# A change to a kernel

A Trainium2 kernel in raw Bass. Each change is traced through the code before it is run; then its result is given, and at the end why.

## The inputs

From the reference program:

~~~python
D_MODEL = 1024
BATCH = 1
SEQ = 512
DEPTH = 1
CHUNK = 64
D_MIX = D_MODEL
HEAD_DIM = 64
ATT_WIDTH = 3 * D_MIX // 8
ATT_HEADS = ATT_WIDTH // HEAD_DIM
ATT_PAST_CHUNKS = 8
ATT_BAND = (ATT_PAST_CHUNKS + 1) * CHUNK
REL_CLIP = 128
ML_WIDTH = 3 * D_MIX // 8
ML_HEADS = ML_WIDTH // HEAD_DIM
CONV_WIDTH = 4
GLA_WIDTH = D_MIX - ATT_WIDTH - ML_WIDTH
GLA_HEADS = 4
GLA_DV = GLA_WIDTH // GLA_HEADS
GLA_DK = GLA_DV // 2
GLA_KW = GLA_HEADS * GLA_DK
GLA_RANK = 16
GLA_TAU = 16.0
IN_SPLITS = (ATT_WIDTH, ATT_WIDTH, ATT_WIDTH, ATT_WIDTH,
             ML_WIDTH, ML_WIDTH, ML_WIDTH, ML_WIDTH, ML_HEADS, ML_HEADS, ML_WIDTH,
             GLA_KW, GLA_KW, GLA_WIDTH, GLA_RANK, GLA_WIDTH)
D_IN = sum(IN_SPLITS)
EPS = 1e-6
NEG = -1e30
MLA_HEADS = 8
QK_NOPE_DIM = 64
QK_ROPE_DIM = 32
QK_HEAD_DIM = QK_NOPE_DIM + QK_ROPE_DIM
V_HEAD_DIM = 64
Q_LORA_RANK = 256
KV_LORA_RANK = 128
ROPE_THETA = 10000.0
Q_BLOCK = 128
MLA_OUT = MLA_HEADS * V_HEAD_DIM
RWKV_HEADS = 8
def setup_inputs(seed=0):
    out = dict(first_inputs(seed))
    for name, value in second_inputs(seed + 1).items():
        if name != "x":
            out[name + "_2"] = value
    return out
def setup_inputs(seed=0):
    import zlib
    import numpy as np
    out = dict(_drawn_inputs(seed))
    spreads = {}
    factors = {'b_alpha': 2.772,
     'rel_bias': 7.004,
     'q_norm_g_2': 3.966,
     'kv_norm_g_2': 3.301,
     'mla_out_g_2': 4.472,
     'rwkv_w2_2': 8.0,
     'rwkv_a0_2': 4.002,
     'rwkv_a2_2': 4.034,
     'rwkv_k_k_2': 8.0,
     'rwkv_k_a_2': 5.991,
     'rwkv_gn_g_2': 6.605,
     'rwkv_gn_b_2': 7.302,
     'router_b_2': 3.964,
     'exp_b1_2': 8.0,
     'exp_b2_2': 6.427,
     'ln2_g_2': 2.809,
     'ln2_b_2': 2.863}
    for name, (base, spread) in spreads.items():
        noise = np.random.default_rng([zlib.crc32(name.encode()), seed]).standard_normal(out[name].shape)
        drawn = base * np.exp(spread * noise) if base else spread * noise
        out[name] = __import__('jax').numpy.asarray(drawn.astype(out[name].dtype))
    for name, factor in factors.items():
        out[name] = (out[name] * factor).astype(out[name].dtype)
    return out
~~~

## The kernel

This version passes the check below. Parts that the changes do not touch are left out, as marked.

~~~python
import math
from contextlib import ExitStack
import concourse.bass as bass
import concourse.mybir as mybir
import numpy as np
ALU = mybir.AluOpType
ACT = mybir.ActivationFunctionType
AX = mybir.AxisListType
F32 = mybir.dt.float32
BF16 = mybir.dt.bfloat16
F32R = mybir.dt.float32r
I32 = mybir.dt.int32
U32 = mybir.dt.uint32
P = 128
SEQ = 512
D = 1024
TT = SEQ // P
DT = D // P
NEG = -1e30
CHUNK = 64
HD = 64
# ... lines 22 to 35 left out
QL, KVL, ROPE, NOPE, VD = 256, 128, 32, 64, 64
QK = NOPE + ROPE
NH = 8
MLA_IN = QL + KVL + ROPE
RW = 512
RH = 8
RP = RH // 2
# ... lines 43 to 63 left out
        self.sem = nc.alloc_semaphore(name=name)
        self.step = step
        self.base = 0
# ... lines 67 to 72 left out
        self.sem = nc.alloc_semaphore(name=name)
# ... lines 74 to 82 left out
        self.banks = ctx.enter_context(nc.psum_tensor("banks", [P, NBANK, 512], F32))
        self.far = ExitStack()
        self.x = ctx.enter_context(nc.sbuf_tensor("x_tokens", [P, TT, D], F32))
        self.ident = ctx.enter_context(nc.sbuf_tensor("ident", [P, P], F32))
# ... lines 87 to 148 left out
        for place, piece in (beside[who] if beside else ()):
# ... lines 150 to 279 left out
def mixers(c, A, mod, b1_parts, unused_rows, y, vec, rows_in):
    nc = c.nc
    H = MH
    signals = []
    def own(name, step=1):
        signals.append(Signal(nc, "mix_" + name, step))
        return signals[-1]
# ... lines 287 to 311 left out
    NA = len(att_units)
# ... lines 313 to 335 left out
    squares, roots, inverses, normed = (own("sums_of_squares"), own("roots"), own("inverse_roots"),
                                        own("rows_normalised"))
# ... lines 338 to 359 left out
    with ExitStack() as ctx:
        def sb(name, shape, dt=F32):
            return ctx.enter_context(nc.sbuf_tensor(name, shape, dt))
# ... lines 363 to 395 left out
        g_col, stat = sb("norm_col", [P, DT]), sb("mix_stat", [P, 2, TT])
        diff, into, outof, carry = (sb(name, [P, TT]) for name in ("gla_diff", "gla_into", "gla_outof", "gla_carry"))
        top, total, rinv = sb("att_top", [P, NA]), sb("att_total", [P, NA]), sb("att_rinv", [P, NA])
# ... lines 399 to 412 left out
        with nc.Block("mixers") as block:
# ... lines 414 to 696 left out
            def _(act):
# ... lines 698 to 807 left out
                for m in range(stop_at):
# ... lines 809 to 847 left out
                    if m == first[8] + 4:
                        nc.scalar.activation(mo[:], mo[:], ACT.Sigmoid).then_inc(gates_made.sem, 1)
# ... lines 850 to 858 left out
            def _(dve):
# ... lines 860 to 941 left out
                def gla_mask(t):
# ... lines 943 to 945 left out
                    v.tensor_tensor(at[:, t % 2, :].rearrange("p (h s) -> p h s", h=GH),
                                    c.banks[:, 4 + t % 2, :].rearrange("p (h s) -> p h s", h=GH),
                                    c.upper[:].unsqueeze(1).broadcast_to([P, GH, P]), ALU.mult).then_inc(gs_masked.sem, 1)
# ... lines 949 to 978 left out
                def att_mask(i):
# ... lines 980 to 986 left out
                    v.tensor_tensor_reduce(out=s_a[:, i % 3, 0:w], in0=c.banks[:, 4 + i % 2, 0:w], in1=bias[:, h % 2, SEQ - w:SEQ],
                                           scale=-1.0, scalar=3.0e38, op0=ALU.add, op1=ALU.min,
                                           accum_out=top[:, i:i + 1]).then_inc(as_max.sem, 1)
                def att_finish(i):
# ... lines 991 to 995 left out
                    place = y[:, t, h * HD:(h + 1) * HD]
# ... lines 997 to 1028 left out
                for t in range(TT + 1):
                    if t >= 1:
                        dve.wait_ge(roots.sem, t)
                        v.reciprocal(stat[:, 1, t - 1:t], stat[:, 1, t - 1:t]).then_inc(inverses.sem, 1)
# ... lines 1033 to 1037 left out
                    v.tensor_scalar(stat[:, 0, t:t + 1], stat[:, 0, t:t + 1], 1.0 / D, RMS_EPS, ALU.mult, ALU.add).then_inc(squares.sem, 1)
# ... lines 1039 to 1110 left out
def spread(v, n):
    return v.unsqueeze(1).broadcast_to([P, n, v.shape[-1]])
def joined(c, name, weights, h, vec, before, after, done_with):
# ... lines 1114 to 1116 left out
    def own(signal, step=1):
        signals.append(Signal(nc, name + "_" + signal, step))
        return signals[-1]
# ... lines 1120 to 1125 left out
    products, taken, weighted, squared = own("products"), own("products_taken"), own("rows_weighted"), own("rows_squared")
# ... lines 1127 to 1136 left out
    wide, made_in = (h, c.x) if entering else (c.x, h)
    with ExitStack() as ctx:
        def sb(what, shape, dt=F32):
            return ctx.enter_context(nc.sbuf_tensor(name + "_" + what, shape, dt))
# ... lines 1141 to 1145 left out
        spare = after["lat"][:].rearrange("p t n -> p (t n)")[:, 0:D] if entering else sb("spare_row", [P, D])[:]
        junk = spare
        with nc.Block(name) as block:
# ... lines 1149 to 1186 left out
            def _(pe):
# ... lines 1188 to 1191 left out
                def project(t):
                    for n in range(2):
                        bank = c.banks[:, 2 * (t % 2) + n, :]
                        if t >= 2:
                            pe.wait_ge(taken.sem, 2 * (t - 2) + n + 1)
# ... lines 1197 to 1257 left out
            def _(act):
# ... lines 1259 to 1267 left out
                def square(t, n):
                    act.wait_ge(taken.sem, 2 * t + n + 1)
                    if t >= 1:
                        act.wait_ge(squared.sem, 2 * t + n - 1)
                    nc.scalar.activation(junk[:, half(n)], c.x[:, t, half(n)], ACT.Square,
                                         accum_out=ms[:, t, n:n + 1]).then_inc(squared.sem, 1)
# ... lines 1274 to 1281 left out
                def root(t):
                    act.wait_ge(variances.sem, t + 1)
                    nc.scalar.activation(s_col[:, t:t + 1], s_col[:, t:t + 1], ACT.Sqrt).then_inc(roots.sem, 1)
# ... lines 1285 to 1302 left out
                if entering:
                    act.wait_ge(squared.sem, 2 * TT)
# ... lines 1305 to 1311 left out
            def _(dve):
# ... lines 1313 to 1331 left out
                def take(t, n):
# ... lines 1333 to 1337 left out
                    if entering:
                        v.tensor_tensor(c.x[:, t, cols], c.x[:, t, cols], bank, ALU.add).then_inc(taken.sem, 1)
                        dve.wait_ge(taken.sem, 2 * t + n + 1)
                        v.tensor_tensor(h[:, t, cols], c.x[:, t, cols], front[:, cols], ALU.mult).then_inc(weighted.sem, 1)
                    else:
                        v.tensor_tensor(h[:, t, cols], bank, front[:, cols], ALU.mult).then_inc(taken.sem, 1)
                        dve.wait_ge(taken.sem, 2 * t + n + 1)
# ... lines 1345 to 1348 left out
                def variance(t, last):
                    c.dve(dve, last)
                    c.dve(dve, v.bn_aggr(mv[:, t, :], stats[:, t, :, :].rearrange("p a b -> p (a b)")))
                    if entering:
                        dve.wait_ge(squared.sem, 2 * t + 2)
# ... lines 1354 to 1377 left out
                def keep_x(t):
# ... lines 1379 to 1382 left out
                    scaled(c.x, wide, t, slice(0, D), shift).then_inc(kept.sem, 1)
# ... lines 1384 to 1405 left out
def hybrid_then_moe(nc, A, out):
    with ExitStack() as ctx:
        c = Core(nc, ctx)
        sums = nc.dram_tensor("token_sums", [SEQ + CAP, D], F32).ap()
# ... lines 1410 to 1416 left out
        with ExitStack() as entry:
# ... lines 1418 to 1422 left out
            lat = late.enter_context(nc.sbuf_tensor("latents", [P, TT, MLA_IN], F32, side="right"))
# ... lines 1424 to 1427 left out
        raw = raw_free.enter_context(nc.sbuf_tensor("rwkv_raw", [P, RWKV_IN // P * SEQ], F32))
        small = rwkv_small(nc, raw_free)
# ... lines 1430 to 1451 left out
def second_projection(c, A, hT, lat, raw, qT, kT, v_tok, flat, small, later, done_with):
    nc = c.nc
    signals = []
    def own(signal, step=1):
        signals.append(Signal(nc, "second_" + signal, step))
        return signals[-1]
# ... lines 1458 to 1468 left out
    sums, roots, normed = own("latent_sums"), own("latent_roots"), own("latents_normed")
    angles, sines, spreads, rotated, arranged = (own("angles"), own("sines"), own("tables_spread"), own("key_rotated"),
                                                 own("rope_weights_arranged"))
    ones_made, squares = own("head_ones_made"), own("key_squares")
    stream, by_act, by_dve, cos_parts = own("stream"), own("taken_by_act"), own("taken_by_dve"), own("query_parts")
    uses = ([("latent", 2, "act", -1), ("latent", 0, "act", -1), ("latent", 1, "dve", -1)] +
            [("value", t, ("act", "dve")[t % 2], 3 + 2 * t) for t in range(TT)] +
            [("key", i, ("dve", "act")[i % 2], 11 + 2 * i) for i in range(4)] +
# ... lines 1477 to 1483 stand in the diff
    for _, _, who, _ in uses:
# ... lines 1485 to 1490 left out
    uq_nope, uq_rope, uk, uv, latT = w(2, NH * NOPE), w(2, NH, ROPE), w(NH * NOPE), w(NH * VD), w(3, SEQ)
    SCALE = QK ** -0.5
    half = ROPE // 2
    with ExitStack() as ctx:
        def sb(what, shape, dt=F32):
            return ctx.enter_context(nc.sbuf_tensor("second_" + what, shape, dt))
# ... lines 1497 to 1499 left out
        gcol, stat = sb("latent_g", [P, 3]), sb("latent_stat", [P, 2, 2, TT])
# ... lines 1501 to 1505 left out
        krot, r4 = sb("k_rotated", [P, TT, ROPE]), sb("rope_parts", [P, 4, TT, half])
# ... lines 1507 to 1513 stand in the diff
        pair = lambda i: slice(2 * i * NOPE, (2 * i + 2) * NOPE)
        with nc.Block("second_projection") as block:
            @block.sync
            def _(sp):
# ... lines 1518 to 1528 left out
                for k in range(2):
                    sp.dma_start(uq_nope[:, k, :].rearrange("p (h d) -> p h d", h=NH), uq_dram[:, k, :, 0:NOPE]).then_inc(up_in.sem, 16)
# ... lines 1531 to 1534 left out
            def _(pool):
# ... lines 1536 to 1541 left out
                pool.dma_start(mu[:], column(A["rwkv_mu_2"].rearrange("a n -> (a n)"), tiles), **slow).then_inc(mu_in.sem, 16)
                nc.gpsimd.memset(p[:, :, 0:1], 0.0).then_inc(cleared.sem, 1)
# ... lines 1544 to 1552 stand in the diff
                    if b == 0:
                        pe.wait_ge(lo_ready.sem, n + 1)
# ... lines 1555 to 1567 left out
                def give(u):
                    what, i, _, _ = uses[u]
# ... lines 1570 to 1573 left out
                    if what == "latent":
                        pe.wait_ge(normed.sem, 1)
# ... lines 1576 to 1584 left out
                    elif what in ("sine", "cosine"):
                        pe.wait_ge(spreads.sem, 1)
                        for t in range(TT):
                            last = nc.tensor.transpose(bank[:, tile(t)], spread_out[:, int(what == "cosine"), t, :], c.ident[:])
# ... lines 1589 to 1595 left out
                    elif what in ("turn_a", "turn_b"):
                        pe.wait_ge(arranged.sem, 1)
                        for k in range(2):
# ... lines 1599 to 1610 stand in the diff
                            last = nc.tensor.transpose(bank[0:ROPE, tile(t)], krot[:, t, :], c.ident[:])
                    last.then_inc(stream.sem, 1)
                for u, use in enumerate(uses):
                    if use[3] < 0:
                        give(u)
                for m in range(end):
                    quarter(*quarters[m])
# ... lines 1618 to 1624 stand in the diff
            @block.scalar
            def _(act):
# ... lines 1627 to 1638 left out
                def previous(i, b):
                    f = feature[i]
                    act.wait_ge(products.sem, i + 1)
                    nc.scalar.activation(p[:, f, 1:SEQ], c.banks[:, b, 0:SEQ - 1], ACT.Copy,
                                         scale=mu[:, f:f + 1]).then_inc(mixed_in.sem, 1)
# ... lines 1644 to 1646 left out
                def square(f):
# ... lines 1648 to 1650 left out
                    nc.scalar.activation(squared[f], p[:, RP + f, :], ACT.Square,
                                         scale=small["cols"][:, 2, f:f + 1]).then_inc(squares.sem, 1)
                def arrange():
                    act.wait_ge(up_in.sem, 16 * 6)
                    for k in range(2):
                        for kind in range(2):
                            for e in range(2):
                                src = uq_rope[:, k, :, (e + kind) % 2:ROPE:2]
                                last = nc.scalar.activation(swapped[:, k, kind, :, e, :], src, ACT.Copy,
                                                            scale=-SCALE if kind == 1 and e == 0 else SCALE)
                    last.then_inc(arranged.sem, 1)
                def take(u):
                    what, i, _, _ = uses[u]
                    bank = bank_of(u)
                    act.wait_ge(stream.sem, u + 1)
                    if what == "latent":
                        if u == 0:
                            act.wait_ge(gain_in.sem, 32)
                        last = nc.scalar.activation(latT[:, i, :], bank, ACT.Copy, scale=gcol[:, i:i + 1])
                    elif what == "value":
                        last = nc.scalar.activation(v_tok[:, i, :], bank, ACT.Copy)
# ... lines 1672 to 1679 stand in the diff
                    else:
                        dst = kT if what == "key" else qT
                        for j in range(2):
                            last = nc.scalar.activation(dst[0:NOPE, 2 * i + j, :], bank[j * NOPE:(j + 1) * NOPE, :], ACT.Copy,
                                                        scale=1.0 if what == "key" else SCALE)
                    last.then_inc(by_act.sem, 1)
                act.wait_ge(sums.sem, 1)
                nc.scalar.activation(stat[:, 1], stat[:, 0], ACT.Sqrt).then_inc(roots.sem, 1)
                high(0)
                high(1)
                for u, use in enumerate(uses):
                    if use[3] < 0 and use[2] == "act":
# ... lines 1692 to 1712 left out
            def _(dve):
# ... lines 1714 to 1790 left out
                for t in range(TT):
                    last = v.tensor_tensor_reduce(out=table[:, 0, tile(t)], in0=lat[:, t, QL:QL + KVL], in1=lat[:, t, QL:QL + KVL],
                                                  scale=1.0, scalar=0.0, op0=ALU.mult, op1=ALU.add,
                                                  accum_out=stat[:, 0, 1, t:t + 1])
                c.dve(dve, last)
                v.tensor_scalar(stat[:, 0, 0, :], stat[:, 0, 0, :], 1.0 / QL, RMS_EPS, ALU.mult, ALU.add)
                v.tensor_scalar(stat[:, 0, 1, :], stat[:, 0, 1, :], 1.0 / KVL, RMS_EPS, ALU.mult, ALU.add).then_inc(sums.sem, 1)
# ... lines 1798 to 1802 left out
                last.then_inc(normed.sem, 1)
# ... lines 1804 to 1810 left out
                for m in range(end + 1):
# ... lines 1812 to 1823 left out
                    for u, use in enumerate(uses):
                        if use[3] + 1 == m and use[3] >= 0 and use[2] == "dve":
                            take(u)
    return [s.sem for s in signals]
def rwkv_small(nc, ctx):
    def sb(name, shape):
# ... lines 1830 to 1836 stand in the diff
    flat = lambda name: A[name].rearrange("a n -> (a n)")
    cols, wa2 = small["cols"], small["wa2"]
    loads = [(wa2[0:LORA_D, :], A["rwkv_w2_2"].rearrange("a k n -> (a k) n")),
             (wa2[LORA_D:P, :], A["rwkv_a2_2"].rearrange("a k n -> (a k) n")),
             (small["g2"][:], A["rwkv_g2_2"].rearrange("a k n -> (a k) n")),
             (small["out_g"][:], over_partitions(flat("mla_out_g_2"), NH * VD)),
             (cols[:, 4, :], column(A["rwkv_r_k_2"].rearrange("a h d -> (a h d)"), RP))]
    loads += [(cols[:, i, :], column(flat(name), RP))
              for i, name in enumerate(("rwkv_w0_2", "rwkv_a0_2", "rwkv_k_k_2", "rwkv_k_a_2"))]
    assert len(loads) == SMALL_LOADS
    return loads
def rwkv_kept(flat):
    w = Carve(flat)
    return dict(ar=w(RP, TT, 2, P), bT=w(RP, SEQ), kT=w(RP, SEQ), inverse=w(TT, RH, P))
def attend_and_prepare(c, raw, qT, kT, v_tok, mix, small, kept, done_with):
    nc = c.nc
    signals = []
    def own(name, step=1):
        signals.append(Signal(nc, "prepare_" + name, step))
        return signals[-1]
    MID = P // 2 - 1
    p = raw[:].rearrange("p (f s) -> p f s", f=RWKV_IN // P)
# ... lines 1859 to 1874 stand in the diff
    tile = lambda t: slice(t * P, (t + 1) * P)
    by_tile = lambda x: x.rearrange("p (t s) -> p t s", t=TT)
# ... lines 1877 to 1887 stand in the diff
    with ExitStack() as ctx:
        def sb(name, shape, **at):
            return ctx.enter_context(nc.sbuf_tensor(name, shape, F32, **at))
# ... lines 1891 to 1893 left out
        top, total, rinv = (sb("attention_" + x, [P, n]) for x in ("top", "total", "rinv"))
        mask = sb("causal_bias", [P, SEQ])
        with nc.Block("attend_and_prepare") as block:
            @block.gpsimd
            def _(pool):
                g = nc.gpsimd
                nc.clear_and_free_semaphores(done_with)
# ... lines 1901 to 1917 stand in the diff
                                                 into[:, f, :].unsqueeze(2).broadcast_to([P, TT, P]), ALU.subtract))
                    g.tensor_tensor(e[:, f, :], F[:, f, :], e[:, f, :], ALU.subtract).then_inc(exponents.sem, 1)
                for f in range(RP):
                    pool.wait_ge(mixes.sem, f + 1)
                    pool.wait_ge(normed.sem, f + 1)
                    g.tensor_tensor(k[:, f, :], k[:, f, :], key_mix[:, f, :], ALU.mult).then_inc(keys_ready.sem, 1)
                    g.tensor_tensor(bT[:, f, :], kk[:, f, :], a[:, f, :], ALU.mult).then_inc(ka_ready.sem, 1)
                for f in range(RP):
                    pool.wait_ge(ar_in.sem, f + 1)
                    g.tensor_tensor(ar[:, f, :, 1, :], by_tile(r[:, f, :]), ar[:, f, :, 1, :], ALU.mult)
                for f in range(RP):
                    pool.wait_ge(F_in.sem, f + 1)
                    g.tensor_tensor(kT_w[:, f, :], k[:, f, :], F[:, f, :], ALU.mult)
            @block.tensor
            def _(pe):
# ... lines 1933 to 1938 left out
                def turn(i):
# ... lines 1940 to 1943 left out
                    for b in range(t + 1):
                        last = nc.tensor.transpose(c.banks[:, 2 + i % 2, tile(b)], s[:, i % 3, tile(b)], c.ident[:])
                    last.then_inc(turned_p.sem, 1)
                def out(i):
                    h, t = units[i]
                    pe.wait_ge(copied_p.sem, i + 1)
                    g = i // NH
                    if h == 0 and g >= 2:
                        pe.wait_ge(taken.sem, g - 1)
                    for b in range(t + 1):
                        last = nc.tensor.matmul(c.banks[:, 4 + g % 2, h * VD:(h + 1) * VD], pT[:, i % 2, tile(b)],
                                                v_tok[:, b, h * VD:(h + 1) * VD], start=(b == 0), stop=(b == t))
                    last.then_inc(out_ready.sem, 1)
                def lora_products(f):
                    if f >= 2:
                        pe.wait_ge(rates_in.sem, f - 1)
# ... lines 1960 to 1990 stand in the diff
                spread_inverses(1)
                for i in range(2, n + 3):
                    if i in (6, 7):
# ... lines 1994 to 2002 stand in the diff
                        turn(i - 2)
                    if i >= 3:
                        out(i - 3)
                for _ in range(IDLE_PRODUCTS):
                    nc.tensor.matmul(c.banks[:, 0, :], c.ident[:], v_tok[:, 0, :], start=True, stop=True)
            @block.scalar
            def _(act):
# ... lines 2010 to 2015 left out
                def exp(i):
                    w = (units[i][1] + 1) * P
                    act.wait_ge(masked.sem, i + 1)
                    nc.scalar.activation(s[:, i % 3, 0:w], s[:, i % 3, 0:w], ACT.Exp, scale=-1.0, bias=top[:, i:i + 1],
                                         accum_out=total[:, i:i + 1]).then_inc(probs.sem, 1)
                def growing(f):
                    if f == 0:
                        act.wait_ge(spread.sem, RP)
                    act.wait_ge(exponents.sem, f + 1)
                    nc.scalar.activation(e[:, f, :], e[:, f, :], ACT.Exp, scale=DECAY).then_inc(e_in.sem, 1)
                    nc.scalar.activation(ar[:, f, :, 1, :], by_tile(F[:, f, :]), ACT.Exp, scale=DECAY).then_inc(ar_in.sem, 1)
                def shrinking(f):
                    act.wait_ge(ar_in.sem, f + 1)
                    nc.scalar.activation(F[:, f, :], F[:, f, :], ACT.Exp, scale=-DECAY).then_inc(F_in.sem, 1)
                for f in range(RP):
                    act.wait_ge(lora_ready.sem, f + 1)
                    nc.scalar.activation(e[:, f, :], lora_bank(f, 0), ACT.Sigmoid, bias=w0[:, f:f + 1]).then_inc(decays_in.sem, 1)
                    nc.scalar.activation(a[:, f, :], lora_bank(f, 1), ACT.Sigmoid, bias=a0[:, f:f + 1]).then_inc(rates_in.sem, 1)
                for i in range(n + 2):
                    if i >= 2:
# ... lines 2036 to 2046 stand in the diff
            def _(dve):
                v = nc.vector
                def hide(i):
                    w = (units[i][1] + 1) * P
                    if i == 0:
                        dve.wait_ge(mask_ready.sem, 1)
# ... lines 2053 to 2055 left out
                    v.tensor_tensor_reduce(out=s[:, i % 3, 0:w], in0=c.banks[:, i % 2, 0:w], in1=mask[:, SEQ - w:SEQ], scale=-1.0,
                                           scalar=3.0e38, op0=ALU.add, op1=ALU.min,
                                           accum_out=top[:, i:i + 1]).then_inc(masked.sem, 1)
                def take(g):
                    t = order[g]
                    of_tile = slice(g * NH, (g + 1) * NH)
                    dve.wait_ge(probs.sem, (g + 1) * NH)
# ... lines 2063 to 2076 stand in the diff
                        last = v.tensor_tensor_scan(F[:, f, tile(t)], c.ones[:], e[:, f, tile(t)], 0.0, ALU.mult, ALU.add)
                    c.dve(dve, last)
                    F_t = by_tile(F[:, f, :])
                    v.tensor_copy(into[:, f, :], F_t[:, :, MID])
                    v.tensor_tensor(outof[:, f, :], F_t[:, :, P - 1], F_t[:, :, MID], ALU.subtract).then_inc(scanned.sem, 1)
                    dve.wait_ge(rates_in.sem, f + 1)
                    v.tensor_scalar(key_mix[:, f, :], a[:, f, :], k_a[:, f:f + 1], omka[:, f:f + 1], ALU.mult, ALU.add).then_inc(mixes.sem, 1)
# ... lines 2084 to 2092 stand in the diff
                                           op0=ALU.mult, op1=ALU.mult).then_inc(normed.sem, 1)
                def bonus_of(f):
# ... lines 2095 to 2100 stand in the diff
                    dve.wait_ge(e_in.sem, f + 1)
                    v.scalar_tensor_tensor(out=ar[:, f, :, 0, :], in0=by_tile(kk[:, f, :]), scalar=-1.0, in1=by_tile(e[:, f, :]),
                                           op0=ALU.mult, op1=ALU.mult)
                def scale_b(f):
                    dve.wait_ge(ka_ready.sem, f + 1)
                    dve.wait_ge(F_in.sem, f + 1)
                    v.tensor_tensor(bT[:, f, :], bT[:, f, :], F[:, f, :], ALU.mult)
                invert_norms()
                v.tensor_scalar(omka, k_a, -1.0, 1.0, ALU.mult, ALU.add)
# ... lines 2110 to 2116 stand in the diff
                hide(3)
                cumulate(3)
                for i in range(4, n):
# ... lines 2120 to 2134 stand in the diff
    c.loaded.passed(SMALL_LOADS)
    return [signal.sem for signal in signals]
def rwkv(c, A, raw, mix, small, kept, flat):
# ... lines 2138 to 2140 left out
    with ExitStack() as ctx:
        tok = ctx.enter_context(nc.sbuf_tensor("rwkv_tok", [P, 3, TT, RW], F32))
        v_tok, b_tok, k_tok = tok[:, 0], tok[:, 1], tok[:, 2]
        free = Carve(raw[:, 0:3 * RP * SEQ])
        o_tok = free(TT, RW)
        rows = lambda name: over_partitions(A[name].rearrange("a n -> (a n)"), RW)
        gate = dict(inputs=gate_in, weights=small["g2"], bonus=small["bonus"], gains=(rows("rwkv_gn_g_2"), rows("rwkv_gn_b_2")),
                    places=(small["wa2"][:], p[:, 3 * RP, :]))
        latent = dict(rows=lambda t: mix[:, t, 0:NH * VD], sums=small["stat"][:, 0, :], roots=small["stat"][:, 1, :],
                      gains=small["out_g"][:])
        return rwkv_core(c, kept["ar"], kept["bT"], kept["kT"], v, kept["inverse"], v_tok, b_tok, k_tok, small["into"], small["outof"],
                         small["bd"], mix[:, :, D - RW:D], o_tok, free, Carve(flat), gate, latent)
def rwkv_core(c, ar, bT, kT, vT, inverse, v_tok, b_tok, k_tok, into, outof, bd, o_part, m0v, free, work, gate, latent):
    nc = c.nc
    signals = []
    def own(name, step=1):
        signals.append(Signal(nc, "rwkv_" + name, step))
        return signals[-1]
# ... lines 2159 to 2163 left out
    scale = Carve(staged.rearrange("p a h s -> p (a h s)"))
    scale_next, rhs = scale(TT - 1, RP, P), scale(RW)
    state = free(TT - 1, RP, P)
    B, S = 4, 32
# ... lines 2168 to 2195 left out
    with ExitStack() as ctx:
        NB = ctx.enter_context(nc.sbuf_tensor("block_rows", [P, S, S], F32))
        XTB = ctx.enter_context(nc.sbuf_tensor("block_inverse_T", [P, S, S], F32))
# ... lines 2199 to 2203 left out
        s_head, r_head = ctx.enter_context(nc.sbuf_tensor("head_sums", [P, TT, RH], F32)), ctx.enter_context(
            nc.sbuf_tensor("head_roots", [P, TT, RH], F32))
        y = NB[:].rearrange("p a b -> p (a b)").rearrange("p (r h s) -> p r h s", r=2, h=4)
        u = XTB[:].rearrange("p a b -> p (a b)").rearrange("p (r n) -> p r n", r=2)
        with nc.Block("rwkv_core") as block:
# ... lines 2209 to 2231 left out
            def _(pool):
                c.pool(pool, nc.gpsimd.memset(above[:], 1.0))
                view = above[:].rearrange("p (a s) -> p a s", a=B)
                nc.gpsimd.affine_select(out=view, in_=view, compare_op=ALU.is_ge, fill=0.0, base=-1,
                                        pattern=[[S, B], [0, S]], channel_multiplier=-1).then_inc(c.masks.sem, 1)
# ... lines 2237 to 2242 left out
                for t in range(TT - 1):
# ... lines 2244 to 2246 left out
                    nc.gpsimd.tensor_tensor(scale_next[:, t], scale_next[:, t], along(into, t + 1), ALU.mult).then_inc(scales.sem, 1)
# ... lines 2248 to 2256 left out
                for t in range(TT):
                    place, root = latent["rows"](t), latent["roots"][:, t:t + 1].broadcast_to([P, NH * VD])
# ... lines 2259 to 2416 left out
            def _(act):
# ... lines 2418 to 2429 left out
                nc.scalar.activation(latent["roots"], latent["sums"], ACT.Sqrt).then_inc(latent_roots.sem, 1)
# ... lines 2431 to 2434 left out
                def root(t, heads=slice(0, RH), more=0):
                    act.wait_ge(variances.sem, t + 1 + more)
                    nc.scalar.activation(r_head[:, t, heads], s_head[:, t, heads], ACT.Sqrt).then_inc(roots.sem, 1)
# ... lines 2438 to 2476 left out
            def _(dve):
                last_rows = latent["rows"](TT - 1)
                c.dve(dve, nc.vector.tensor_tensor_reduce(out=X0.rearrange("p t h s -> p (t h s)")[:, 0:NH * VD], in0=last_rows,
                                                          in1=last_rows, scale=1.0, scalar=0.0, op0=ALU.mult, op1=ALU.add,
                                                          accum_out=latent["sums"][:, TT - 1:TT]))
# ... lines 2482 to 2502 left out
                for i in range(S - 1):
                    n, m = i + 1, S - 1 - i
                    product = tmp[:, 0:n * m].rearrange("p (a b) -> p a b", a=n)
                    place = XTB[:, 0:n, i + 1:S]
# ... lines 2507 to 2533 left out
                def gate_rows(t, k=None):
                    heads, cols = part_of(k)
                    dve.wait_ge(roots.sem, t + 1 + (k or 0))
                    own_rows, place, root = m0v[:, t, cols], o_part[:, t, cols], r_head[:, t, heads]
# ... lines 2538 to 2542 left out
                    nc.vector.tensor_tensor(place, place, shift_row[:, t, cols], ALU.add).then_inc(gated.sem, 1)
# ... lines 2544 to 2617 left out
def load_expert_chunk(c, A, engine, e, ch, place=None):
# ... lines 2619 to 2626 left out
def experts(c, A, h, h_rows, bias_rows, sums, gates, slots, plan, vec, out, gates_T, bias2, rb, done_with):
    nc = c.nc
    HALF = FF // 2
    with ExitStack() as ctx:
        def sb(name, shape, dt=F32):
            return ctx.enter_context(nc.sbuf_tensor(name, shape, dt))
# ... lines 2633 to 2660 left out
        base, last_gate, last_pos = sb("last_base", [P, 1]), sb("last_gate", [P, TT]), sb("last_position", [P, TT])
        own = lambda name, step=1: Signal(nc, name, step)
# ... lines 2663 to 2678 left out
        squares = [lin[:].rearrange("p a n -> p (a n)"), sig[:].rearrange("p a n -> p (a n)")]
# ... lines 2680 to 3230 left out
~~~

## The check

Each version is built for the chip and then run in the instruction-level simulator with its race detector on. The run must end, and the outputs must be finite and agree with the reference within bounds. A version can fail by a data race, a semaphore race, a deadlock, NaN or inf, wrong values, a read of memory that it has not written, or a refusal by the build. The simulator fills memory that was never written with NaN and refuses most reads of bytes that still belong to an earlier tile.

## Change 1, to the kernel above

~~~diff
--- before.py
+++ after.py
@@ -1477,7 +1477,8 @@
             [("sine", 0, "act", 19), ("cosine", 0, "act", 20)] +
             [("query", i, ("dve", "act")[i % 2], 22 + 2 * i) for i in range(4)] +
             [("turn_a", 0, "dve", 30), ("turn_b", 0, "dve", 31), ("key_turn", 0, "act", 33),
-             ("turn_a", 1, "dve", 35), ("turn_b", 1, "dve", 36), ("norm", 0, "act", 40)])
+             ("turn_a", 1, "dve", 35), ("turn_b", 1, "dve", 36)] +
+            [("norm", t, "act", 40 + 2 * t) for t in range(TT)])
     sine_at = next(u for u, use in enumerate(uses) if use[0] == "sine")
     bank_of = lambda u: c.banks[:, 4 + u % 4, :]
     count = {"act": [0], "dve": [0]}
@@ -1507,7 +1508,7 @@
         swapped = sb("rope_weights", [P, 2, 2, NH, 2, half])
         more = sb("key_squares", [P, 2, SEQ])
         squared = [spread_out[:, i].rearrange("p t s -> p (t s)") for i in range(2)] + [more[:, i, :] for i in range(2)]
-        norm, ones_of = small["norm"][:], small["ones_of"][:]
+        norm, bd = small["norm"][:], small["bd"][:]
         junk = turned_q[:].rearrange("p a s -> p (a s)").rearrange("p (t n) -> p t n", t=TT)
         w_in = A["w_in_2"].rearrange("a (k p) n -> p (a k) n", p=P)
         uq_dram = A["w_uq_2"].rearrange("a (k p) (h d) -> p (a k) h d", p=P, h=NH)
@@ -1544,9 +1545,9 @@
                 for place, source in later:
                     pool.dma_start(place, source, **slow).then_inc(c.loaded.sem, 16)
                 pool.wait_ge(cleared.sem, 1)
-                c.pool(pool, nc.gpsimd.memset(ones_of, 0.0))
-                c.pool(pool, nc.gpsimd.memset(ones_of[0:64, 0:1], 1.0))
-                nc.gpsimd.memset(ones_of[64:P, 1:2], 1.0).then_inc(ones_made.sem, 1)
+                c.pool(pool, nc.gpsimd.memset(bd, 0.0))
+                c.pool(pool, nc.gpsimd.memset(bd[0:64, 0:64], 1.0))
+                nc.gpsimd.memset(bd[64:P, 64:P], 1.0).then_inc(ones_made.sem, 1)
             @block.tensor
             def _(pe):
                 def quarter(n, g, q, b):
@@ -1599,12 +1600,11 @@
                             cols = swapped[:, k, int(what == "turn_b"), 4 * i:4 * i + 4].rearrange("p h e j -> p (h e j)")
                             last = nc.tensor.matmul(bank, cols, latT[:, k, :], start=(k == 0), stop=(k == 1))
                     elif what == "norm":
-                        pe.wait_ge(ones_made.sem, 1)
-                        pe.wait_ge(squares.sem, RP)
-                        for t in range(TT):
-                            for f in range(RP):
-                                last = nc.tensor.matmul(bank[:, t * RH + 2 * f:t * RH + 2 * f + 2], squared[f][:, tile(t)], ones_of,
-                                                        start=True, stop=True)
+                        if i == 0:
+                            pe.wait_ge(ones_made.sem, 1)
+                            pe.wait_ge(squares.sem, RP)
+                        for f in range(RP):
+                            last = nc.tensor.matmul(bank[:, tile(f)], squared[f][:, tile(i)], bd, start=True, stop=True)
                     else:
                         pe.wait_ge(rotated.sem, 1)
                         for t in range(TT):
@@ -1618,7 +1618,7 @@
                     for u, use in enumerate(uses):
                         if use[3] == m:
                             give(u)
-                spare = next(u for u, use in enumerate(uses) if use[0] == "key_turn")
+                spare = next(u for u, use in enumerate(uses) if use[0] == "norm")
                 pe.wait_ge(by_act.sem, count["act"][spare + 1])
                 for _ in range(IDLE_PRODUCTS):
                     nc.tensor.matmul(bank_of(spare), c.ident[:], latT[:, 2, :], start=True, stop=True)
@@ -1672,8 +1672,9 @@
                     elif what in ("sine", "cosine"):
                         last = nc.scalar.activation(table[:, int(what == "cosine"), :], bank, ACT.Copy)
                     elif what == "norm":
-                        nc.scalar.activation(norm.rearrange("p t h -> p (t h)"), bank[:, 0:TT * RH], ACT.Sqrt)
-                        last = nc.scalar.activation(p[:, 3 * RP + 1, :], p[:, 3 * RP + 1, :], ACT.Sigmoid)
+                        last = nc.scalar.activation(norm[:, i, :], bank[:, 0:RW:64], ACT.Sqrt)
+                        if i == TT - 1:
+                            last = nc.scalar.activation(p[:, 3 * RP + 1, :], p[:, 3 * RP + 1, :], ACT.Sigmoid)
                     elif what == "key_turn":
                         for h in range(NH):
                             last = nc.scalar.activation(kT[NOPE:QK, h, :], bank[0:ROPE, :], ACT.Copy)
@@ -1830,7 +1831,7 @@
         return ctx.enter_context(nc.sbuf_tensor(name, shape, F32))
     return dict(into=sb("rwkv_into", [P, RP, TT]), outof=sb("rwkv_outof", [P, RP, TT]), bonus=sb("rwkv_bonus", [P, TT, RH]),
                 bd=sb("pair_blocks", [P, P]), g2=sb("rwkv_g2", [P, RW]), cols=sb("rwkv_cols", [P, 6, RP]),
-                wa2=sb("lora_w", [P, RW]), ones_of=sb("pair_select", [P, 2]), norm=sb("kk_norms", [P, TT, RH]), out_g=sb("mla_out_gain", [P, NH * VD]), stat=sb("lat_stat", [P, 2, TT]))
+                wa2=sb("lora_w", [P, RW]), norm=sb("kk_norms", [P, TT, RH]), out_g=sb("mla_out_gain", [P, NH * VD]), stat=sb("lat_stat", [P, 2, TT]))
 SMALL_LOADS = 9
 IDLE_PRODUCTS = 2
 def rwkv_small_loads(A, small):
@@ -1859,16 +1860,14 @@
     r, k = p[:, 0:RP, :], p[:, RP:2 * RP, :]
     lora = p[:, 3 * RP, :]
     ar, bT, kT_w = kept["ar"], kept["bT"], kept["kT"]
-    into, outof, bonus, bd, wa2, stat, ones_of, norm = (small[name][:] for name in (
-        "into", "outof", "bonus", "bd", "wa2", "stat", "ones_of", "norm"))
+    into, outof, bonus, bd, wa2, stat, norm = (small[name][:] for name in (
+        "into", "outof", "bonus", "bd", "wa2", "stat", "norm"))
     w0, a0, k_k, k_a, r_k, omka = (small["cols"][:, i, :] for i in range(6))
     ar_flat = ar.rearrange("p f t k s -> p (f t k s)")
     spare = kept["inverse"].rearrange("p t h s -> p (t h s)")
     halves = lambda x, i: x[:, i * RP * SEQ:(i + 1) * RP * SEQ].rearrange("p (f s) -> p f s", f=RP)
-    select = ar_flat[0:RH, RP * SEQ:RP * SEQ + RW].rearrange("p (f s) -> p f s", f=RP)
-    inv_rows = ar_flat[0:RH, RP * SEQ + RW:RP * SEQ + RW + SEQ]
+    wide = ar_flat[:, RP * SEQ:2 * RP * SEQ].rearrange("p (t n) -> p t n", t=TT)
     key_mix, bonus_in = halves(spare, 0), halves(spare, 1)
-    junk = lambda t: spare[:, t * NH * VD:(t + 1) * NH * VD]
     order = tuple(range(TT))
     units = [(h, t) for t in order for h in range(NH)]
     n = len(units)
@@ -1877,11 +1876,12 @@
     DECAY = -float(np.exp(-0.5))
     lora_bank = lambda f, k: c.banks[:, (6, 2)[f % 2] + k, :]
     lora_ready, decays_in, rates_in = own("lora_ready"), own("decays_in"), own("rates_in")
-    selected, mask_ready, inv_ready = own("head_rows_selected"), own("causal_mask_ready"), own("norms_inverted")
-    inv_turned, inv_copied, spread, normed = own("inverses_turned"), own("inverses_copied"), own("inverses_spread"), own("kk_normed")
+    mask_ready, inv_ready = own("causal_mask_ready"), own("norms_inverted")
+    widened, spread, normed = own("inverses_widened"), own("inverses_spread"), own("kk_normed")
     mixes, keys_ready, scanned, exponents = own("key_mixes"), own("keys_ready"), own("decays_summed"), own("exponents")
     e_in, ar_in, F_in = own("before_factors"), own("up_to_factors"), own("inverse_factors")
-    bonus_products, bonus_ready, ka_ready = own("bonus_products"), own("bonus_ready"), own("kk_by_rate")
+    bonus_products, bonus_ready, bonus_taken, ka_ready = (own("bonus_products"), own("bonus_ready"), own("bonus_taken"),
+                                                          own("kk_by_rate"))
     scored, masked, probs, turned_p, copied_p = (own("scores"), own("masked"), own("probabilities"), own("probabilities_turned"),
                                                  own("probabilities_copied"))
     out_ready, taken = own("heads_out"), own("tile_taken")
@@ -1901,17 +1901,10 @@
                 c.pool(pool, g.memset(mask[:], 0.0))
                 g.affine_select(out=mask[:, SEQ - P:SEQ], in_=mask[:, SEQ - P:SEQ], compare_op=ALU.is_ge, fill=NEG, base=0,
                                 pattern=[[-1, P]], channel_multiplier=1).then_inc(mask_ready.sem, 1)
-                pool.wait_ge(mask_ready.sem, 1)
-                flat_select = select.rearrange("p f s -> p (f s)")
-                c.pool(pool, g.memset(flat_select, 1.0))
-                c.pool(pool, g.affine_select(out=flat_select, in_=flat_select, compare_op=ALU.is_ge, fill=0.0, base=0,
-                                             pattern=[[1, RW]], channel_multiplier=-64))
-                g.affine_select(out=flat_select, in_=flat_select, compare_op=ALU.is_ge, fill=0.0, base=63,
-                                pattern=[[-1, RW]], channel_multiplier=64).then_inc(selected.sem, 1)
-                pool.wait_ge(selected.sem, 1)
-                c.pool(pool, g.memset(bd, 0.0))
-                for j in range(2):
-                    c.pool(pool, g.memset(bd[j * 64:(j + 1) * 64, j * 64:(j + 1) * 64], 1.0))
+                pool.wait_ge(inv_ready.sem, 1)
+                for t in range(TT):
+                    g.tensor_copy(wide[:, t, :].rearrange("p (h d) -> p h d", h=RH),
+                                  norm[:, t, :].unsqueeze(2).broadcast_to([P, RH, 64])).then_inc(widened.sem, 1)
                 pool.wait_ge(scanned.sem, RP)
                 for f in range(RP):
                     c.pool(pool, g.tensor_tensor(by_tile(F[:, f, :]), by_tile(F[:, f, :]),
@@ -1960,31 +1953,28 @@
                     nc.tensor.matmul(lora_bank(f, 0), wa2[0:LORA_D, tile(f)], lora[0:LORA_D, :], start=True, stop=True)
                     nc.tensor.matmul(lora_bank(f, 1), wa2[LORA_D:P, tile(f)], lora[LORA_D:P, :], start=True,
                                      stop=True).then_inc(lora_ready.sem, 1)
-                def head_sums(x, bank):
-                    for t in range(TT):
-                        for f in range(RP):
-                            last = nc.tensor.matmul(bank[:, t * RH + 2 * f:t * RH + 2 * f + 2], x[:, f, tile(t)], ones_of,
-                                                    start=True, stop=True)
-                    return last
-                def turn_inverses():
-                    pe.wait_ge(inv_ready.sem, 1)
-                    for t in range(TT):
-                        last = nc.tensor.transpose(c.banks[0:RH, 5, tile(t)], norm[:, t, :], c.ident[:])
-                    last.then_inc(inv_turned.sem, 1)
+                def head_sums(t):
+                    if t == 0:
+                        pe.wait_ge(bonus_products.sem, RP)
+                    if t >= 2:
+                        pe.wait_ge(bonus_taken.sem, t - 1)
+                    for f in range(RP):
+                        last = nc.tensor.matmul(c.banks[:, 6 + t % 2, tile(f)], bonus_in[:, f, tile(t)], bd, start=True, stop=True)
+                    last.then_inc(bonus_ready.sem, 1)
                 def spread_inverses(f):
                     if f == 0:
-                        pe.wait_ge(selected.sem, 1)
-                        pe.wait_ge(inv_copied.sem, 1)
+                        pe.wait_ge(widened.sem, TT)
                     if f >= 2:
                         pe.wait_ge(normed.sem, f - 1)
-                    nc.tensor.matmul(c.banks[:, 6 + f % 2, :], select[:, f, :], inv_rows, start=True, stop=True).then_inc(spread.sem, 1)
+                    for t in range(TT):
+                        last = nc.tensor.transpose(c.banks[:, 6 + f % 2, tile(t)], wide[:, t, tile(f)], c.ident[:])
+                    last.then_inc(spread.sem, 1)
                 lora_products(0)
                 lora_products(1)
                 scores(0)
                 scores(1)
                 lora_products(2)
                 lora_products(3)
-                turn_inverses()
                 scores(2)
                 pe.wait_ge(rates_in.sem, RP)
                 spread_inverses(0)
@@ -1994,9 +1984,8 @@
                         spread_inverses(i - 4)
                     elif i < 10:
                         nc.tensor.matmul(c.banks[:, 5, 0:256], c.ident[:], v_tok[:, 0, 0:256], start=True, stop=True)
-                    if i == 14:
-                        pe.wait_ge(bonus_products.sem, RP)
-                        head_sums(bonus_in, c.banks[:, 6, :]).then_inc(bonus_ready.sem, 1)
+                    if 25 <= i < 25 + TT:
+                        head_sums(i - 25)
                     if i + 1 < n:
                         scores(i + 1)
                     if i - 2 < n:
@@ -2036,11 +2025,11 @@
                         copy(i - 2)
                     if i < n:
                         exp(i)
-                    if 8 <= i < 8 + RP:
-                        growing(i - 8)
                     if 12 <= i < 12 + RP:
-                        shrinking(i - 12)
-                    if i == 16:
+                        growing(i - 12)
+                    if 17 <= i < 17 + RP:
+                        shrinking(i - 17)
+                    if i == 21:
                         nc.scalar.activation(into, into, ACT.Exp, scale=DECAY)
                         nc.scalar.activation(outof, outof, ACT.Exp, scale=DECAY)
             @block.vector
@@ -2063,14 +2052,14 @@
                     c.dve(dve, v.reciprocal(rinv[:, of_tile], total[:, of_tile]))
                     dve.wait_ge(out_ready.sem, (g + 1) * NH)
                     place = mix[:, t, 0:NH * VD]
-                    v.tensor_tensor(place.rearrange("p (h d) -> p h d", h=NH),
-                                    c.banks[:, 4 + g % 2, :].rearrange("p (h d) -> p h d", h=NH),
-                                    rinv[:, of_tile].unsqueeze(2).broadcast_to([P, NH, VD]), ALU.mult).then_inc(taken.sem, 1)
+                    last = v.tensor_tensor(place.rearrange("p (h d) -> p h d", h=NH),
+                                           c.banks[:, 4 + g % 2, :].rearrange("p (h d) -> p h d", h=NH),
+                                           rinv[:, of_tile].unsqueeze(2).broadcast_to([P, NH, VD]), ALU.mult)
                     if g == TT - 1:
                         return
-                    dve.wait_ge(taken.sem, g + 1)
-                    v.tensor_tensor_reduce(out=junk(t), in0=place, in1=place, scale=1.0, scalar=0.0, op0=ALU.mult,
-                                                  op1=ALU.add, accum_out=stat[:, 0, t:t + 1])
+                    c.dve(dve, last)
+                    v.tensor_tensor_reduce(out=c.banks[:, 4 + g % 2, :], in0=place, in1=place, scale=1.0, scalar=0.0, op0=ALU.mult,
+                                           op1=ALU.add, accum_out=stat[:, 0, t:t + 1]).then_inc(taken.sem, 1)
                 def cumulate(f):
                     dve.wait_ge(decays_in.sem, f + 1)
                     for t in range(TT):
@@ -2084,9 +2073,6 @@
                 def invert_norms():
                     c.dve(dve, v.tensor_scalar(norm, norm, 1e-12, None, ALU.max))
                     v.reciprocal(norm, norm).then_inc(inv_ready.sem, 1)
-                def copy_inverses():
-                    dve.wait_ge(inv_turned.sem, 1)
-                    v.tensor_copy(inv_rows, c.banks[0:RH, 5, :]).then_inc(inv_copied.sem, 1)
                 def normalise(f):
                     dve.wait_ge(spread.sem, f + 1)
                     v.scalar_tensor_tensor(out=kk[:, f, :], in0=k[:, f, :], scalar=k_k[:, f:f + 1], in1=c.banks[:, 6 + f % 2, :],
@@ -2095,6 +2081,9 @@
                     dve.wait_ge(keys_ready.sem, f + 1)
                     v.scalar_tensor_tensor(out=bonus_in[:, f, :], in0=r[:, f, :], scalar=r_k[:, f:f + 1], in1=k[:, f, :],
                                            op0=ALU.mult, op1=ALU.mult).then_inc(bonus_products.sem, 1)
+                def take_bonus(t):
+                    dve.wait_ge(bonus_ready.sem, t + 1)
+                    v.tensor_copy(bonus[:, t, :], c.banks[:, 6 + t % 2, 0:RW:64]).then_inc(bonus_taken.sem, 1)
                 def minus_kk(f):
                     if f == 0:
                         dve.wait_ge(normed.sem, RP)
@@ -2110,7 +2099,6 @@
                 hide(0)
                 hide(1)
                 cumulate(0)
-                copy_inverses()
                 cumulate(1)
                 hide(2)
                 cumulate(2)
@@ -2120,15 +2108,14 @@
                     hide(i)
                     if 4 <= i < 4 + RP:
                         normalise(i - 4)
-                    if 8 <= i < 8 + RP:
-                        bonus_of(i - 8)
-                    if 12 <= i < 12 + RP:
-                        minus_kk(i - 12)
-                    if 16 <= i < 16 + RP:
-                        scale_b(i - 16)
-                    if i == 20:
-                        dve.wait_ge(bonus_ready.sem, 1)
-                        v.tensor_copy(bonus.rearrange("p t h -> p (t h)"), c.banks[:, 6, 0:TT * RH])
+                    if 14 <= i < 14 + RP:
+                        minus_kk(i - 14)
+                    if 18 <= i < 18 + RP:
+                        bonus_of(i - 18)
+                    if 22 <= i < 22 + RP:
+                        scale_b(i - 22)
+                    if 27 <= i < 27 + TT:
+                        take_bonus(i - 27)
                     if i >= 11 and i % NH == 3:
                         take(i // NH - 1)
                 take(TT - 1)
~~~

### Trace

1. Hunks in order.
- `uses`: one "norm" use becomes four, at steps 40, 42, 44, 46; banks `4 + u % 4`.
- `ones_of` is replaced by `bd` [128,128], built on Pool in `second_projection`; `ones_made`.
- PE norm: per tile i, four matmuls of 128 columns against `bd`.
- `spare` moves from "key_turn" to the first "norm" use.
- ACT norm: Sqrt of `bank[:, 0:RW:64]` into `norm[:, i, :]`; Sigmoid only at i = 3.
- `ones_of`, `select`, `inv_rows`, `junk` go; `wide` is `ar_flat[:, 2048:4096]`.
- Signals `widened` and `bonus_taken` come in; `selected`, `inv_turned`, `inv_copied` go.
- Pool: broadcast copies `norm` to `wide`, replacing the select and `bd` building.
- PE: `head_sums(t)` at i = 25..28 in banks 6/7; `spread_inverses` by transposes; `turn_inverses` goes.
- ACT: `growing` at 12..15, `shrinking` at 17..20, `into`/`outof` Exp at 21.
- DVE: `take` writes its reduce output into bank `4 + g % 2`, which now carries `taken`; `minus_kk` 14..17, `bonus_of` 18..21, `scale_b` 22..25, `take_bonus` 27..30.

2. Are the new norm uses reached? They are given where `use[3] == m` for m in `range(end)`. The definition of `end`, the bank-reuse wait at the top of `give` and the ACT take loop are left out.
Indices: latent 0..2, value 3..6, key 7..10, sine 11, cosine 12, query 13..16, turns 17..21, norm 22..25. Norm banks are 6, 7, 4, 5. The idle products write `bank_of(22)` = bank 6 after `pe.wait_ge(by_act.sem, count["act"][spare + 1])`, which covers the Sqrt of use 22. Uses 23..25 are read from banks 7, 4, 5, so bank 6 is free.

3. Norm values. `squared[f][:, tile(i)]` is K = 128 features by M = 128 tokens; `bd` gives column c the sum over the 64 features of its head. Columns 0, 64, ..., 448 are heads 2f and 2f+1 in order, 8 values for `norm[:, i, :]`. Each matmul is a whole group (`start=True, stop=True`); the Trainium skill, "PSUM — Partial Sum Buffer", states that such a matmul clears bits, not data, so neighbours survive. The three `bd` memsets are chained by `c.pool`, the last increments `ones_made`, and PE waits for it at i = 0.

4. `wide`. `ar` has 4·4·2·128 = 4096 elements; `wide` is its part f = 2, 3, shaped [128, 4, 512]. Pool waits `inv_ready` ≥ 1, reads `norm` in SBUF, and writes four disjoint rows; `widened` reaches 4 and PE waits `widened` ≥ TT. Transposing `wide[:, t, tile(f)]` puts feature on partitions and token on columns of bank `6 + f % 2`, the layout `normalise` reads. Is `wide` overwritten while PE reads it? `growing(0)` waits `spread` ≥ 4 before any write of `ar[:, f, :, 1, :]`; `minus_kk` waits `normed` ≥ 4 and `e_in`. Both follow the last transpose.

5. Banks 6/7. LoRA products use them for f = 0, 2; `pe.wait_ge(rates_in.sem, RP)` precedes `spread_inverses(0)`. Spread 2 and 3 wait `normed` 1 and 2. `head_sums(0)` waits `bonus_products` ≥ 4; `bonus_of(3)` waits `keys_ready` 4, whose Pool instruction waits `normed` 4, so the last read of both banks is finished. t = 2, 3 wait `bonus_taken` 1, 2: the copies out of banks 6 and 7 respectively.

6. Cycles, early. PE `spread_inverses(0)` follows `scores(2)` and needs Pool, which needs only DVE's first two instructions. DVE `normalise(0)` follows `hide(4)`, needing `scores(4)` at PE i = 3, after spreads 0 and 1. `normalise(2)` follows `hide(6)` and needs spread 2 at PE i = 6, which waits `normed` 1, given after `hide(4)`. `scores(7)` is issued in the same trip i = 6. `normalise(3)` needs PE i = 7, which waits `normed` 2. No loop forms.

7. Cycles, late. `minus_kk(0)` after `hide(14)` needs `growing(0)` after `exp(12)`; `exponents` come from Pool after `scanned` 4, given before the DVE loop. `scale_b(3)` after `hide(25)` needs `shrinking(3)` at ACT i = 20. PE i = 25 needs `bonus_of(3)`, after `hide(21)`, needing `scores(21)` at i = 20. PE i = 27 calls `head_sums(2)` and waits `take_bonus(0)`, which follows `hide(27)`; `scores(27)` was issued at i = 26 and `head_sums(0)` at 25. PE i = 28 waits `take_bonus(1)` after `hide(28)`; `scores(28)` is issued at i = 27 behind `head_sums(2)`. Between them DVE runs `take(2)` at i = 27, needing `out_ready` 24: `out(23)` at PE i = 26, and `probs` 24. `take_bonus(3)` after `hide(30)` needs `head_sums(3)` at i = 28. All satisfiable.

8. `take`. The reduce writes fp32 to PSUM from two SBUF inputs, a 4-byte write allowed for VectorE. `c.dve(dve, last)` orders it after the read of the same bank and the write of `place`. `out` for g = 2 waits `taken` 1, g = 3 waits 2; both come from reduces of g = 0, 1. `out(16)` at PE i = 19 needs `take(0)` at DVE i = 11; `out(24)` at i = 27 needs `take(1)` at DVE i = 19. The first matmul there has `start=True`, so the junk is overwritten. Bank 5 filler matmuls stop at i = 9, before `out(8)` at i = 11.

9. Removed waits. Pool lost `mask_ready` and `selected` self-waits; the copies do not touch `mask`, and `select` is gone. PE lost `inv_ready`, `selected`, `inv_copied`, replaced by `widened`. Bank 5 no longer holds inverses.

10. `into`. Pool reads `into[:, f, :]` in the first, `c.pool`-waited subtraction; ACT's Exp at i = 21 follows `growing(3)`, which waited `exponents` 4. `outof` was written under `scanned` 4, ahead of `exponents`.

11. `key_mix` and `bonus_in` are the two halves of `spare`. The removed `junk(t)` covered `spare[0:1536]`, so that overlap disappears.

12. Pool reads. `bT = kk·a` follows `normed`. `kT_w = k·F` waits `F_in`, which implies `keys_ready` only through queue order, on the same partitions per core; `F_in` now arrives later. DVE `bonus_of(f)` waits `keys_ready` f+1, and after that Pool only reads `r[:, f, :]` and `k[:, f, :]`. `F` is overwritten in place by `shrinking(f)` after `ar_in` f+1. Do `ar` writes collide? `minus_kk` writes slot 0, Pool slot 1, after `ar_in`. Where `e`, `F`, `kk`, `a` live is left out; the moved steps keep their semaphore waits.

13. The Sigmoid at i = 3 carries the last `by_act` increment, and the Sqrt of tile 3 carries none; no later PE write to bank 5 is printed in this block, as the idle products target bank 6. `norm` is next read after the block ends.

14. Weighing. No printed line gives a certain fault. The riskiest new access is the PE write of banks 6/7 in `head_sums` against the DVE reads, closed by `pe.wait_ge(bonus_products.sem, RP)` and `pe.wait_ge(bonus_taken.sem, t - 1)`; next is `wide` inside `ar`, closed by `act.wait_ge(spread.sem, RP)`. The open points are the unprinted `end` and the unprinted bank waits. The version is expected to pass.

Verdict before the run: it passes the check (chance of passing: 77 in 100).

### Result

The version failed with a data race.

~~~text
RaceCondition: Single-core race (core 0)
READ(rwkv_raw) without proper synchronization with prior op WRITE(rwkv_raw) which is Pool instruction #171, but this READ is only synchronized with Pool instructions through #170.
Prior Instruction I-4830 :  PL TensorTensor wait:S[prepare_kk_normed]>=1 out=[dt.float32@rwkv_raw_set+2048:[[7168, 128], [1, 512]]] in=[dt.float32@rwkv_raw_set+2048:[[7168, 128], [1, 512]], dt.float32@rwkv_kept_set+8192:[[12288, 128], [1, 512]]] op=AluOpType.mult  update:S[prepare_keys_ready]++1
Current Instruction I-4853 :  PL TensorTensor wait:S[prepare_inverse_factors]>=1 out=[dt.float32@rwkv_kept_set+6144:[[12288, 128], [1, 512]]] in=[dt.float32@rwkv_raw_set+2048:[[7168, 128], [1, 512]], dt.float32@prepare_room_set+2048:[[8192, 128], [1, 512]]] op=AluOpType.mult 
~~~

## Trying a fix

The message sets Pool's product I-4853, which waits `prepare_inverse_factors` >= 1 and reads `rwkv_raw_set+2048`, that is `k[:, 0, :]`, against Pool's in-place product I-4830, which wrote it and raises `keys_ready`. Pool is synchronised only through #170, one short of #171. No Pool wait names `keys_ready`. Before the change `shrinking(f)` followed `exp(12 + f)`, which needs `hide(12 + f)`, issued after `bonus_of(3)` at trip 11 had waited for four `keys_ready`. Now `shrinking(0)` follows `exp(17)`, while `bonus_of(0)` comes at trip 18; the line `if 18 <= i < 18 + RP:` broke the chain. `shrinking(3)` at trip 20 sees only `bonus_of(1)`, so every f is exposed. Pool must wait on its own `keys_ready`. One wait for all RP before the last loop mends all four and keeps the new order.

~~~diff
--- before.py
+++ after.py
@@ -1919,4 +1919,5 @@
                     pool.wait_ge(ar_in.sem, f + 1)
                     g.tensor_tensor(ar[:, f, :, 1, :], by_tile(r[:, f, :]), ar[:, f, :, 1, :], ALU.mult)
+                pool.wait_ge(keys_ready.sem, RP)
                 for f in range(RP):
                     pool.wait_ge(F_in.sem, f + 1)
~~~

The four increments come from Pool instructions issued before the wait and depend on nothing after it, so no deadlock arises. At the full count RP no increment is left uncounted, and every write of `k` is complete before any `kT_w` product. The remaining risk is a second dependency that the moved steps carried silently, such as one on `bonus_in` or banks 6 and 7; their printed waits look sufficient. Chance of passing: 87 in 100.

The patched version passed the check.

The run confirms that the added wait orders the `kT_w` products after all four writes of `k`; it was not run on a chip. The patch cures the fault and undoes nothing of the change. The first product now also waits for the writes of the other three f, which Pool issues earlier in any case. `pool.wait_ge(keys_ready.sem, f + 1)` inside the loop is the narrower place, not tried.

## Why change 1 failed

The deciding rule comes from the message: Pool queue order does not count, so a semaphore chain or an explicit drain must link write and read. Before the change that chain ran from the `keys_ready` waits in `bonus_of` through `masked` to `F_in`; afterwards, for f = 0 and 1, the latest Pool work that `F_in` carries is what `growing` had waited for, `exponents` 4, which Pool raises before its first write of `k`. For f = 2 and 3 it also carries `keys_ready` 1 and 2, through `bonus_of(0)` and `bonus_of(1)`, where 3 and 4 are needed.

Harm on a chip is not settled. The Trainium skill, "GPSIMD Engine Reference", warns of stale reads of partitions that another core wrote. Here each core rereads its own partitions, with 11 Pool instructions in between for f = 0, so the message is stricter than that warning.

The trace in hindsight. Step 12 reached the pair and closed it wrongly: "`kT_w = k·F` waits `F_in`, which implies `keys_ready` only through queue order, on the same partitions per core; `F_in` now arrives later." It took Pool queue order for synchronisation and a later `F_in` for a safer one. `shrinking` moved five trips (12 to 17), but `bonus_of`, whose wait on `keys_ready` the chain used, moved ten (8 to 18). Comparing `hide(17 + f)` with `bonus_of(f)` trip by trip would have shown that the first precedes the second for every f.

The same step's "the moved steps keep their semaphore waits" holds for direct waits and misses this indirect chain. Step 14's "No printed line gives a certain fault" is therefore false: the lines that decide it are printed.

To carry over. When a change moves steps to other loop trips on several engines, take each Pool read of data that Pool wrote with no direct wait on the writer's semaphore, and redo by trip number the cross-engine chain that used to order them. The race detector does not accept Pool queue order in place of that chain.
